# A change to a kernel

A Trainium2 kernel in raw Bass. Each change is traced through the code before it is run; then its result is given, and at the end why.

## The inputs

From the reference program:

~~~python
D_MODEL = 1024
BATCH = 1
SEQ = 512
DEPTH = 1
DEC_BATCH = 8
DEC_SEQ = 4
PAST_LEN = 512
PAGE_SIZE = 128
HEAD_DIM = 64
HEADS_PER_GROUP = 8
GROUP_WINDOWS = (128, 512, 2048)
GROUP_DILATIONS = (1, 4, 16)
N_GROUPS = 3
ATTN_HEADS = N_GROUPS * HEADS_PER_GROUP
ATTN_WIDTH = ATTN_HEADS * HEAD_DIM
ATTN_OUT_WIDTH = HEADS_PER_GROUP * HEAD_DIM
ROPE_THETA = 10000.0
CONV_DIM = D_MODEL
CONV_WIDTH = 31
N_BRANCHES = 2
IN_COLS = 3 * ATTN_WIDTH + 2 * CONV_DIM + N_BRANCHES * D_MODEL
PEER_HEADS = 8
N_KEYS = 128
N_EXPERTS = N_KEYS * N_KEYS
PEER_TOPK = 16
PEER_QDIM = 256
PEER_HALF = PEER_QDIM // 2
PEER_BLOCK = 256
RMS_EPS = 1e-6
LN_EPS = 1e-5
kernel_name = 'conformer_dilated_peer_hybrid_step'
F32 = jnp.float32
_drawn_inputs = setup_inputs
def setup_inputs(seed: int = 0) -> dict:
    key = jax.random.key(seed)
    ks = jax.random.split(key, 24)
    def nrm(k, shape, scale):
        return jax.random.normal(k, shape, F32) * scale
    lens = [min(w, PAST_LEN) for w in GROUP_WINDOWS]
    return {
        'x_prompt': nrm(ks[0], (BATCH, SEQ, D_MODEL), 1.0),
        'x_sample': nrm(ks[1], (DEC_BATCH, DEC_SEQ, D_MODEL), 1.0),
        'cache_kv_g1': nrm(ks[2], (DEPTH, DEC_BATCH, lens[0], 2, HEADS_PER_GROUP, HEAD_DIM), 1.0),
        'cache_kv_g2': nrm(ks[3], (DEPTH, DEC_BATCH, lens[1], 2, HEADS_PER_GROUP, HEAD_DIM), 1.0),
        'cache_kv_g3': nrm(ks[4], (DEPTH, DEC_BATCH, lens[2], 2, HEADS_PER_GROUP, HEAD_DIM), 1.0),
        'state_conv': nrm(ks[5], (DEPTH, DEC_BATCH, CONV_WIDTH - 1, CONV_DIM), 0.5),
        'norm1_w': 1.0 + nrm(ks[6], (DEPTH, D_MODEL), 0.02),
        'w_in': nrm(ks[7], (DEPTH, D_MODEL, IN_COLS), D_MODEL ** -0.5),
        'q_norm_w': 1.0 + nrm(ks[8], (DEPTH, HEAD_DIM), 0.02),
        'k_norm_w': 1.0 + nrm(ks[9], (DEPTH, HEAD_DIM), 0.02),
        'conv_w': nrm(ks[10], (DEPTH, CONV_WIDTH, CONV_DIM), CONV_WIDTH ** -0.5),
        'conv_b': nrm(ks[11], (DEPTH, CONV_DIM), 0.02),
        'conv_ln_g': 1.0 + nrm(ks[12], (DEPTH, CONV_DIM), 0.02),
        'conv_ln_b': nrm(ks[13], (DEPTH, CONV_DIM), 0.02),
        'w_conv_proj': nrm(ks[14], (DEPTH, CONV_DIM, D_MODEL), CONV_DIM ** -0.5),
        'w_attn_proj': nrm(ks[15], (DEPTH, ATTN_OUT_WIDTH, D_MODEL), ATTN_OUT_WIDTH ** -0.5),
        'w_out': nrm(ks[16], (DEPTH, D_MODEL, D_MODEL), D_MODEL ** -0.5),
        'norm2_w': 1.0 + nrm(ks[17], (DEPTH, D_MODEL), 0.02),
        'w_peer_q': nrm(ks[18], (DEPTH, D_MODEL, PEER_HEADS * PEER_QDIM), D_MODEL ** -0.5),
        'peer_sub_keys': nrm(ks[19], (DEPTH, PEER_HEADS, 2, N_KEYS, PEER_HALF), PEER_HALF ** -0.5),
        'expert_u': nrm(ks[20], (DEPTH, N_EXPERTS, D_MODEL), D_MODEL ** -0.5),
        'expert_v': nrm(ks[21], (DEPTH, N_EXPERTS, D_MODEL), PEER_HEADS ** -0.5),
    }
def setup_inputs(seed=0):
    import zlib
    import numpy as np
    out = dict(_drawn_inputs(seed))
    spreads = {}
    factors = {'q_norm_w': 19.938,
     'k_norm_w': 3.663,
     'conv_ln_g': 7.74,
     'conv_ln_b': 12.724,
     'norm2_w': 8.834}
    for name, (base, spread) in spreads.items():
        noise = np.random.default_rng([zlib.crc32(name.encode()), seed]).standard_normal(out[name].shape)
        drawn = base * np.exp(spread * noise) if base else spread * noise
        out[name] = __import__('jax').numpy.asarray(drawn.astype(out[name].dtype))
    for name, factor in factors.items():
        out[name] = (out[name] * factor).astype(out[name].dtype)
    return out
~~~

## The kernel

This version passes the check below. Parts that the changes do not touch are left out, as marked.

~~~python
from contextlib import ExitStack
import numpy as np
import concourse.bass as bass
from concourse import mybir
F32 = mybir.dt.float32
U32 = mybir.dt.uint32
ALU = mybir.AluOpType
ACT = mybir.ActivationFunctionType
AX = mybir.AxisListType.X
P = 128
D = 1024
DC = D // P
SEQ = 512
NT = SEQ // P
# ... lines 15 to 18 left out
HD, HG, NG = 64, 8, 3
GW = HG * HD
AW = NG * GW
HP = HG // 2
QW = NG * P
# ... lines 24 to 73 left out
    half = HD // 2
# ... lines 75 to 101 left out
PAIRS = ((0, 1, NT), (2, 3))
# ... lines 103 to 107 left out
J_ORDER = {0: (0, 1, 2, 3), 1: (0, 1, 2, 3), NT: (0,), 2: (2, 3, 1, 0), 3: (2, 3, 1, 0)}
# ... lines 109 to 114 left out
LAST_OF = {(t, j): BASE[t] + len(J_ORDER[t]) * PER_HEAD * (PH - 1) + PER_HEAD * n + PER_HEAD - 1 for t in STEP_TILES for n, j in enumerate(J_ORDER[t])}
def finishes():
    out = []
    for t in STEP_TILES:
        for b in (0, 1):
            ends = [LAST_OF[t, j] for j in J_ORDER[t] if j // 2 == b]
# ... lines 121 to 123 left out
FIN = finishes()
# ... lines 125 to 131 left out
    of = [f for f, (_, u, c) in enumerate(FIN) if c == b and STEP_TILES.index(u) < STEP_TILES.index(t)]
    return of[-1] if of else None
def slot_before(t, j):
    of = [u for u in STEP_TILES[:STEP_TILES.index(t)] if j in J_ORDER[u]]
# ... lines 136 to 138 left out
RING = 6
# ... lines 140 to 148 left out
RANK = ("mm", "X0", "X1", "XT", "G", "U", "W", "B", "q1", "v", "g", "q3", "q2", "c", "a", "w", "LM", "LV", "Q", "E", "CE", "P", "O", "C", "H", "M", "T", "S", "L1", "LS", "L2", "LN", "LA",
        "MT", "N0", "ND", "NP", "N1", "HT", "k", "SC", "QT", "DS", "DN", "DM", "DT", "DV", "DE", "DH", "uo", "ko", "vo", "hs", "ro", "so", "hl", "kv", "ul")
ORDER = {k: n for n, k in enumerate(RANK)}
def plan():
    units, tasks = [], {}
    def put(tick, task):
        tasks.setdefault(int(tick), []).append(task)
    now, ends = 0, {}
    def use(t, kind, *rest):
        nonlocal now
        n, u = MM[kind], (kind, t, *rest)
        some = [(0, n)] if t == NT else [(k, k + 2) for k in range(0, n, 2)]
        for k in some:
            put(now, ("mm", u, *k))
            now += 1
        ends[u] = now - 1
        return now - 1
    def each(p, kind, *rest):
        units.append((kind, p, *rest))
        for t in PAIRS[p]:
            yield t, use(t, kind, *rest)
    def inputs(t, at):
        put(at, ("X0", t))
# ... lines 172 to 177 stand in the diff
                inputs(t, 4 * n)
            now = 4
        for c in range(4):
            for t, e in each(p, "glu", c):
                put(e + 1, ("G", t, c))
                if p == 0:
# ... lines 184 to 195 left out
        conv_first = now + 2
        free_at = 0
        for hp in range(HP):
# ... lines 199 to 235 left out
            if p == 0 and hp == 2:
                put(now, ("kv", 0))
        first = scored
        for q in range(4):
            for t, e in each(p, "gate", q):
# ... lines 241 to 245 left out
        if p == 0:
            for d, v in ((0, ("DS", 0, 0)), (5, ("DS", 0, 1)), (6, ("DN", 0)), (7, ("DM", 0)), (8, ("DT", 0, 0)), (9, ("DT", 0, 1)), (13, ("DV", 0, 0)),
                         (18, ("DV", 0, 1)), (19, ("DE", 0)), (21, ("DH", 0))):
                put(first + d, v)
            for d, name in ((8, "L1"), (9, "LM"), (10, "LS"), (12, "L2"), (13, "LV"), (14, "LN"), (15, "LA")):
                put(first + d, (name, NT))
            again = max(first + 23, conv_last + 6)
            for d, v in ((0, ("DS", 1, 0)), (5, ("DS", 1, 1)), (6, ("DN", 1)), (7, ("DM", 1)), (8, ("DT", 1, 0)), (9, ("DT", 1, 1)), (13, ("DV", 1, 0)),
                         (18, ("DV", 1, 1)), (19, ("DE", 1)), (21, ("DH", 1))):
                put(again + d, v)
            assert first + 15 < conv_last
        ends["late", p] = max(now, last) + 2
# ... lines 258 to 292 stand in the diff
            put(now + 7, ("hl", 1))
        else:
            now += 7
        ends[p] = now
    return units, [sorted(tasks.get(n, []), key=lambda v: ORDER[v[0]]) for n in range(now)], ends
UNITS, TICKS, ENDS = plan()
UNIT_NO = {s: u for u, s in enumerate(UNITS)}
def in_order(*names):
    return [v for tick in TICKS for v in tick if v[0] in names]
USES = [v[1] for v in in_order("mm") if v[2] == 0]
USE_NO = {u: n for n, u in enumerate(USES)}
NTH = {v: n for name in {v[0] for tick in TICKS for v in tick} for n, v in enumerate(in_order(name))}
XS = [v[1] for v in in_order("M")]
XN = {x: n for n, x in enumerate(XS)}
# ... lines 307 to 317 stand in the diff
def pe_cost(v):
    if v[0] == "mm":
        if v[1][1] == NT:
            return 2.2
        return {"qkv": 0.7}.get(v[1][0], 0.89) * (v[3] - v[2])
    return PE_COST.get(v[0], 0.0)
def step_marks():
    cost = np.array([sum(map(pe_cost, tick)) + 0.1 for tick in TICKS])
    marks = [0] * len(TICKS)
    early = np.cumsum(cost[START + 7:ENDS[0]])
    for n in range(START + 7, ENDS[0]):
        marks[n] = min(16, int(early[n - START - 7] / 3.2))
    lo, hi = marks[ENDS[0] - 1], BASE[2] - LAG
    rest = np.cumsum(cost[ENDS[0]:])
    for n in range(ENDS[0], len(TICKS)):
        marks[n] = lo + int((hi - lo) * rest[n - ENDS[0]] / rest[-1] + 1e-9)
    return marks
MARK = step_marks()
# ... lines 336 to 344 left out
ITEMS = item_list()
# ... lines 346 to 356 left out
    for q, (at, _, _) in enumerate(ITEMS):
# ... lines 358 to 370 left out
        self.no = {k: n for n, k in enumerate(keys)}
# ... lines 372 to 374 left out
        self.count = []
# ... lines 376 to 412 left out
    return Uses(USES, [z_reader(s) for s in USES], 2), Uses(sk, sr, 2), Uses(tk, [READ_BY_A] * len(tk)), Uses(ok, [READ_BY_V] * len(ok))
ZB, SB, TB, OB = bank_uses()
def turn_banks():
    held, before, last = {}, {}, [None, None]
# ... lines 417 to 429 left out
UNIT_WIDTH = {"glu": DC * 512, "qkv": DC * QW, "gate": DC * 512, "cp": DC * 512, "ap": 4 * 512, "wo": DC * 512, "wq": DC * 512}
# ... lines 431 to 456 left out
        first, last = ENDS["conv", p]
# ... lines 458 to 469 left out
    first, last = ENDS["glu", NT, 3] + 3, ENDS["qkv", NT, 2, 0]
# ... lines 471 to 474 left out
def program(nc, a, sc):
    with ExitStack() as ctx:
# ... lines 477 to 480 left out
        def sem(name):
            return ctx.enter_context(nc.semaphore(name))
        def sems(name, n):
            return [sem(f"{name}{j}") for j in range(n)]
        cst = sb("cst", [P, C_W])
        ring = sb("ring", [P, RING, 2 * D])
        wts = sb("wts", [P, 2, DC * 512])
# ... lines 488 to 534 left out
        flat = ring[:, :, :].rearrange("p r d -> p (r d)")
# ... lines 536 to 564 left out
        def squares(k):
            return feat("sq", NT) if k == NT else kvr[:, 2 * D:4 * D].rearrange("p (c t) -> p c t", c=DC)
# ... lines 567 to 577 left out
        def turned_q(t):
            return qpTd if t == NT else hoT[:, t % 2, :, :]
        zb = [ps("z0"), ps("z1")]
        sbk = [ps("s0"), ps("s1")]
        tpb, ob = ps("t"), ps("o")
        acc = [ps("acc0"), ps("acc1")]
# ... lines 584 to 590 stand in the diff
        z_ready, z_free = sem("z_ready"), [sem("z_free_v"), sem("z_free_a")]
        s_ready, s_free = sem("s_ready"), [sem("s_free_v"), sem("s_free_a")]
        tp_ready, tp_free = sem("tp_ready"), sem("tp_free")
        o_ready, o_free = sem("o_ready"), sem("o_free")
        chain, chain_p = sem("chain"), sem("chain_p")
        xsq, xrs, h_ready, pad_ready, sg_ready = sem("xsq"), sem("xrs"), sem("h_ready"), sem("pad_ready"), sem("sg_ready")
        z_sq, z_ss, z_rstd, r_ready, r_out = sem("z_sq"), sem("z_ss"), sem("z_rstd"), sem("r_ready"), {t: sem(f"r_out{t}") for t in (0, 1, NT)}
        v_out, hist_out, hist_in, ub_out = sems("v_out", 2), sems("hist_out", 2), sems("hist_in", 2), sems("ub_out", 2)
        e_ready = sem("e_ready")
        conv_v, conv_d = sem("conv_v"), sem("conv_d")
        taps_in, uh_in, diag_ready = sem("taps_in"), sems("uh_in", 2), sem("diag_ready")
        d_ready, q_ready, std_ready, yn_ready, act_ready = sem("d_ready"), sem("q_ready"), sem("std_ready"), sem("yn_ready"), sem("act_ready")
        mix_ready, n_sq, n_rs, h2_ready, row_out, drow_out = sem("mix_ready"), sem("n_sq"), sem("n_rs"), sem("h2_ready"), sems("row_out", 2), sem("drow_out")
        sco_out, so_out = sems("sco_out", 2), sem("so_out")
        qz_ready, k_in, k_used, d_out = sem("qz_ready"), sems("k_in", 4), sem("k_used"), sem("d_out")
        dm_ready, de_ready, own_ready = sem("dm_ready"), sem("de_ready"), sem("own_ready")
        sco_in, pick_ready, smp_in = sem("sco_in"), sem("pick_ready"), sem("smp_in")
        half_done, top_ready, ex_ready, ig_ready = sem("half_done"), sem("top_ready"), sem("ex_ready"), sem("ig_ready")
        rep_in, xg_in, y_out = sems("rep_in", 4), sems("xg_in", 2), sems("y_out", 2)
        row_in = sems("row_in", RING)
        dot_ready, gel_ready, by_ready, fold_ready = sem("dot_ready"), sem("gel_ready"), sem("by_ready"), sem("fold_ready")
# ... lines 612 to 618 stand in the diff
            return ident[:, SUB * j:SUB * (j + 1)]
        def o_last(p, hp):
            return max(OB.no["O", HG * t + 2 * hp + 1] for t in PAIRS[p] if t != NT) + 1
        def o_phase(p):
            return max(OB.no["O", x] for x in XS if PH_OF[pair(x)[0]] == p) + 1
        def out_last(table, p, hp):
            return max(table[t, hp] for t in PAIRS[p] if (t, hp) in table)
# ... lines 626 to 628 left out
        def bank_free(eng, pool, by_sems, key):
            at = pool.before(key)
            if at is not None:
# ... lines 632 to 635 left out
        def rep_count(t, j):
            return 64 * (1 + sum(j in J_ORDER[u] for u in STEP_TILES[:STEP_TILES.index(t)]))
        sco_at = {v[1:]: i for i, v in enumerate(in_order("SC")) if PH_OF[v[1]] == 0}
        k_at = {v[1:]: i for i, v in enumerate(in_order("k"))}
        dec_done = ("SC", NT, 3)
        block = ctx.enter_context(nc.Block())
        @block.sync
        def _(eng):
# ... lines 644 to 653 stand in the diff
                lo = 0 if g == 0 else P * t
                return a[f"kv{g}p"][0, 0].rearrange("t w h e -> t w (h e)")[lo:lo + P, w, P * hp:P * (hp + 1)]
            def caches(p):
                kind, first = ("k", "v", "k", "v")[p // 2], 4 * (p // 4)
                if p:
                    eng.wait_ge(k_used, p)
                for b4 in range(4):
                    eng.dma_start(kv[:, b4, :], a[f"{kind}_cache"][first + b4][:, HP * CACHED // 2 * (p % 2):HP * CACHED // 2 * (p % 2 + 1)]).then_inc(k_in[b4], 16)
            def load_last_u(c):
                if c >= 2:
                    eng.wait_ge(tp_ready, TB.no["W", c - 2, GROUPS - 2] + 1)
                    eng.wait_ge(s_ready, SB.no["W", c - 2, GROUPS - 1] + 1)
                eng.dma_start(last_u[c % 2], sc["uh"][:, 2 * P * c:2 * P * (c + 1)]).then_inc(uh_in[c % 2], 16)
            def load_scores(q):
                _, t, h = ITEMS[q]
# ... lines 669 to 690 left out
            def load_residual(f):
                _, t, b = FIN[f]
# ... lines 693 to 702 left out
            def store(f):
                _, t, b = FIN[f]
# ... lines 705 to 716 left out
            def steps_upto(last):
                for i in range(done[0], last):
                    if SCORES_AT.get(i, 0) > 1 and PH_OF[ITEMS[SCORES_AT[i]][1]] == 0:
                        load_scores(SCORES_AT[i])
                    for u, j in rep_at.get(i, ()):
                        load_rep(u, j)
                    if i in store_at:
                        store(store_at[i])
                    if i in residual_at:
                        load_residual(residual_at[i])
                done[0] = max(done[0], last)
# ... lines 728 to 732 left out
            eng.dma_start(xd, xs).then_inc(xd_in, 16)
            load(1)
            eng.dma_start(trig, a["trig"]).then_inc(rope_in, 16)
            eng.dma_start(qTs[:, 0:HD], a["q_norm_w"].to_broadcast([P, HD])).then_inc(rope_in, 16)
            eng.dma_start(qTs[:, HD:2 * HD], a["k_norm_w"].to_broadcast([P, HD])).then_inc(rope_in, 16)
            eng.dma_start(cst[:, C_MASK:], a["consts"][:, C_MASK:]).then_inc(rest_in, 16)
# ... lines 739 to 745 stand in the diff
                    eng.wait_ge(tp_ready, TB.no["XT", NT, 1] + 1)
                    eng.dma_start(smp, a["sample_consts"]).then_inc(smp_in, 16)
                    eng.dma_start(a["conv_s"][0][:, 0:PAD - NS, :], a["state_conv"][0][:, NS:PAD, :]).then_inc(so_out, 16)
                for p in range(2):
                    if n == ENDS["late", p]:
                        eng.wait_ge(o_free, o_phase(p))
# ... lines 752 to 755 left out
                        for t in PAIRS[p][0:2]:
                            eng.dma_start(x1s[:, t % 2, :], a["x_prompt"][0, P * t:P * (t + 1), :]).then_inc(late_in, 16)
                        eng.dma_start(w2, a["norm2_w"].to_broadcast([P, D])).then_inc(late_in, 16)
                        if p == 0:
                            eng.dma_start(pt[:, D:D + 2 * P], a["taps"]).then_inc(taps_in, 16)
                            for j in range(2):
                                eng.wait_ge(ub_out[j], max(UB_OUT[i] for i, (t, _) in enumerate(GLU) if i % 2 == j and PH_OF[t] == 0))
# ... lines 763 to 775 left out
                for v in tick:
# ... lines 777 to 797 left out
                    elif v[0] == "vo":
                        t, hp = v[1:]
                        freed(eng, ZB, z_free, ("qkv", t, hp, 2))
                        if t == NT:
                            for g in range(NG):
                                eng.dma_start(kv_rows(g, 1, t, hp), vn[SMP * g:SMP * (g + 1), P * hp:P * (hp + 1)]).then_inc(d_out, 16)
# ... lines 804 to 806 left out
                    elif v[0] == "hs":
                        t, hp = v[1:]
                        eng.wait_ge(tp_free, TB.no["Q", t, hp, 1] + 1)
# ... lines 810 to 823 left out
                    elif v[0] == "ro":
                        t = v[1]
                        eng.wait_ge(h2_ready, NTH["N1", t] + 1)
# ... lines 827 to 850 left out
                if n == ENDS["wo", 0, 1] + 6:
                    eng.wait_ge(tp_ready, TB.no["MT", NT, 1] + 1)
# ... lines 853 to 865 left out
            for t in (2, 3, NT):
                eng.wait_ge(r_out[t if t == NT else t % 2], R_OUT[t, HP - 1])
            eng.wait_ge(d_out, 16 * HP * NG)
            eng.wait_ge(so_out, 16)
        @block.gpsimd
        def _(eng):
# ... lines 872 to 880 left out
            def conv_sample(last):
                out = feat("y", NT).rearrange("p c (b s) -> p c b s", s=NS)
                for tap in range(taps[0], last):
                    w = cw[:, :, tap:tap + 1].unsqueeze(3).to_broadcast([P, DC, NB, NS])
                    win = uS[:, :, :, tap:tap + NS]
                    if tap == 0:
                        eng.wait_ge(tp_free, TB.no["U", NT, 3] + 1)
# ... lines 888 to 896 left out
            def steps_upto(last):
                for i in range(done[0], min(last, STEPS)):
                    t, h, j, s = ST[i]
                    if j == J_ORDER[t][0] and s == 0:
                        q = ITEM_NO[t, h]
                        eng.wait_ge(pick_ready, q + 1)
                    if i >= RING:
                        eng.wait_ge(v_used, i - RING + 1)
                    elif i == 0:
# ... lines 906 to 911 stand in the diff
            eng.memset(uT[:, :, 0:PAD], 0.0).then_inc(pad_ready, 1)
            eng.memset(qzf, 0.0).then_inc(qz_ready, 1)
            for n, tick in enumerate(TICKS):
                if n >= START:
                    steps_upto(MARK[n - 1] + RING)
                for v in tick:
                    if v[0] == "X0":
                        t = v[1]
                        m = tile_rows(t)
                        eng.wait_ge(xsq, NTH[v] + 1)
                        power(xss[0:m, 0, 1:2], xss[0:m, 0, 0:1], m, 1, 1.0 / D).then_inc(xrs, 1)
                    elif v[0] == "q1":
                        t = v[1]
                        m, w = (NG * SMP, 2) if t == NT else (P, 6)
# ... lines 926 to 928 left out
                    elif v[0] == "N0" and v[1] != NT:
                        eng.wait_ge(n_sq, NTH[v] + 1)
                        power(xss[:, 1, 1:2], xss[:, 1, 0:1], P, 1, 1.0 / D).then_inc(n_rs, 1)
                    elif v[0] == "NP":
                        eng.wait_ge(tp_free, TB.no["ND", NT] + 1)
                        power(xss[:, 1, 1:2], xss[:, 1, 0:1], P, 1, 1.0 / D).then_inc(n_rs, 1)
                conv_sample(conv_sample_at(n, TAPS))
            steps_upto(STEPS)
        @block.tensor
        def _(eng):
            def turn(key):
                last = HELD_BEFORE[key]
                if last in TB.no:
                    eng.wait_ge(tp_free, TB.no[last] + 1)
                elif last:
                    eng.wait_ge(o_free, OB.no[last] + 1)
# ... lines 945 to 951 stand in the diff
                elif u == ("cp", t, 0):
                    eng.wait_ge(act_ready, NTH["LA", NT if t == NT else PH_OF[t]] + 1)
                elif u == ("ap", t, 0):
                    if t == NT:
                        eng.wait_ge(tp_free, TB.no["DH", 1] + 1)
                    else:
                        eng.wait_ge(tp_free, TB.no["H", HG * t + HG - 1] + 1)
                elif u == ("wo", t, 0):
                    eng.wait_ge(tp_free, TB.no["MT", t, 1] + 1)
                elif u == ("wq", t, 0):
                    eng.wait_ge(tp_free, TB.no["HT", t, 1] + 1)
            def multiply(u, k0, k1):
                kind, t = u[0], u[1]
                depth = MM[kind]
                if k0 == 0:
                    use_begins(u)
                of = heads_out(t) if kind == "ap" else feat({"cp": "y", "wo": "m", "wq": "h2"}.get(kind, "h"), t)
                rows = buffer(unit_of(u)).rearrange("p (k c) -> p k c", k=depth)
                bank = zb[USE_NO[u] % 2]
# ... lines 971 to 980 left out
                if k1 == depth:
                    mm.then_inc(z_ready, 1)
            def scores(x, r):
                t, hp, _ = pair(x)
                if r == 0:
                    eng.wait_ge(tp_free, TB.no["Q", t, hp, 1] + 1)
                    if t % 2:
                        eng.wait_ge(tp_free, TB.no["Q", t - 1, hp, 1] + 1)
# ... lines 989 to 999 left out
            def weigh(x):
                t, hp, w = pair(x)
                some = blocks_of(t)
                eng.wait_ge(tp_free, TB.no["T", x, turn_groups(t) - 1] + 1)
# ... lines 1004 to 1009 left out
            def sample_scores(bt, half):
                a_, b_ = sbk[SB.bank(("DS", bt, "a"))], sbk[SB.bank(("DS", bt, "b"))]
                if half == 0:
                    bank_free(eng, SB, s_free, ("DS", bt, "a"))
                    bank_free(eng, SB, s_free, ("DS", bt, "b"))
                    eng.wait_ge(tp_free, TB.no["Q", NT, HP - 1, 1] + 1)
# ... lines 1016 to 1025 left out
                mm.then_inc(k_used, 1)
# ... lines 1027 to 1035 left out
            def sample_turn(bt, q):
# ... lines 1037 to 1041 left out
                mm.then_inc(tp_ready, 1)
            def sample_weigh(bt, half):
                if half == 0:
                    turn(("DV", bt))
                    eng.wait_ge(tp_free, TB.no["DT", bt, 1] + 1)
# ... lines 1047 to 1056 left out
                mm.then_inc(k_used, 1)
                if half:
                    eng.wait_ge(k_used, 4 * bt + 4)
                    eng.sem_inc(o_ready, 1)
            def shift(c, k):
# ... lines 1062 to 1078 left out
                mm.then_inc(s_ready if k % 2 else tp_ready, 1)
            def convolve(c, m):
                turn(("C", c, m))
                eng.wait_ge(diag_ready, 2 * c + m + 1)
                eng.wait_ge(tp_free, TB.no["W", c, 4 * m + 2] + 1)
# ... lines 1084 to 1097 left out
            def copy_rows(n, t, j):
                if n:
                    eng.wait_ge(rep_ready, n)
                else:
                    eng.wait_ge(h2_ready, NTH["N1", 3] + 1)
# ... lines 1103 to 1109 left out
            def steps_upto(last):
                for i in range(done[0], last):
                    if i in TAIL_PICKS:
                        spread(TAIL_PICKS[i])
                    for made in MADE.get(i, ()):
                        copy_rows(*made)
                    t, h, j, s = ST[i]
                    b, col = j // 2, 256 * (j % 2)
                    if h == 0 and s == 0 and J_ORDER[t].index(j) % 2 == 0:
                        f = fin_before(t, b)
                        if f is not None:
                            eng.wait_ge(y_ready, f + 1)
                        eng.matmul(acc[b][:, :], zeros, cst[:, 0:512], start=True, stop=False)
                        if t in PAIRS[1]:
                            eng.wait_ge(h2_ready, NTH["N1", t] + 1)
                            for k in (2 * b, 2 * b + 1):
                                for c in range(QUAD):
                                    eng.matmul(acc[b][SUB * c:SUB * (c + 1), 256 * (k % 2):256 * (k % 2) + 256], own_rows(k), x1s[:, t % 2, 256 * c:256 * (c + 1)], start=False, stop=False)
                    eng.wait_ge(fold_ready, i + 1)
                    for c in range(QUAD):
                        mm = eng.matmul(acc[b][SUB * c:SUB * (c + 1), col:col + 256], fold[:, i % 4, :], ring[:, i % RING, D + 256 * c:D + 256 * (c + 1)],
                                        start=False, stop=(i == FIN[FIN_NO[t, b]][0]))
                    mm.then_inc(v_used, 1)
                done[0] = max(done[0], last)
            eng.wait_ge(c_in, 32)
            for n, tick in enumerate(TICKS):
                if n == ENDS["glu", 0, 3]:
                    eng.wait_ge(rest_in, 16)
                for v in tick:
                    if v[0] == "mm":
                        multiply(*v[1:])
                    elif v[0] == "XT":
# ... lines 1142 to 1148 left out
                        mm.then_inc(tp_ready, 1)
                    elif v[0] == "U":
# ... lines 1151 to 1161 left out
                        mm.then_inc(tp_ready, 1)
                    elif v[0] == "Q":
# ... lines 1164 to 1172 left out
                        mm.then_inc(tp_ready, 1)
# ... lines 1174 to 1176 left out
                    elif v[0] == "T":
# ... lines 1178 to 1183 left out
                        mm.then_inc(tp_ready, 1)
# ... lines 1185 to 1192 left out
                    elif v[0] == "H":
                        turn(v)
                        eng.wait_ge(o_free, OB.no["O", v[1]] + 1)
                        eng.transpose(held(v)[:, 0:P], ho[:, :], ident).then_inc(tp_ready, 1)
# ... lines 1197 to 1215 left out
                    elif v[0] == "MT":
# ... lines 1217 to 1224 left out
                        mm.then_inc(tp_ready, 1)
                    elif v[0] == "ND":
                        turn(v)
                        eng.wait_ge(n_sq, NTH["N0", NT] + 1)
                        for c in range(QUAD):
                            mm = eng.matmul(held(v)[SMP * c:SMP * (c + 1), 0:1], cst[:, C_FOLD:C_FOLD + SMP], xss[:, 1, 0:1], start=True, stop=True)
                        mm.then_inc(tp_ready, 1)
                    elif v[0] == "HT":
                        t, q = v[1:]
                        turn(v)
                        eng.wait_ge(h2_ready, NTH["N1", t] + 1)
# ... lines 1236 to 1240 left out
                        mm.then_inc(tp_ready, 1)
                    elif v[0] == "QT":
# ... lines 1243 to 1250 left out
                        mm.then_inc(tp_ready, 1)
                    elif v[0] == "SC":
# ... lines 1253 to 1255 left out
                        eng.wait_ge(tp_free, TB.no["QT", t, j] + 1)
# ... lines 1257 to 1268 left out
                    elif v[0] == "DH":
# ... lines 1270 to 1274 left out
                        mm.then_inc(tp_ready, 1)
# ... lines 1276 to 1278 left out
        def _(eng):
# ... lines 1280 to 1284 left out
            def steps_upto(last):
                for i in range(done[0], min(last, STEPS)):
                    t, h, j, s = ST[i]
                    if j == J_ORDER[t][0] and s == 0:
                        eng.wait_ge(pick_ready, ITEM_NO[t, h] + 1)
                    if i >= 2:
                        eng.wait_ge(fold_ready, i - 1)
                    eng.activation(by_pick[:, i % 2, :], cst[:, C_FOLD:C_FOLD + SUB], ACT.Copy, scale=picks(i, 1)).then_inc(by_ready, 1)
                    eng.wait_ge(dot_ready, i + 1)
                    if i >= 4:
                        eng.wait_ge(v_used, i - 3)
                    eng.activation(gel[:, i % 4:i % 4 + 1], dots[:, i % 4:i % 4 + 1], ACT.Gelu).then_inc(gel_ready, 1)
                    eng.wait_ge(gel_ready, i + 1)
                    eng.wait_ge(by_ready, i + 1)
                    eng.activation(fold[:, i % 4, :], by_pick[:, i % 2, :], ACT.Copy, scale=gel[:, i % 4:i % 4 + 1]).then_inc(fold_ready, 1)
                    for n, u, k in MADE.get(i, ()):
                        eng.wait_ge(rep_made, n + 1)
                        eng.wait_ge(dot_ready, slot_before(u, k) + 1)
                        for w in range(2):
                            ins = eng.activation(rep[:, k, 512 * w:512 * (w + 1)], zb[w][:, :], ACT.Copy)
                        ins.then_inc(rep_ready, 1)
                    for q, p in PARTS.get(i, ()):
                        if p == 4:
                            head_exp(q)
                done[0] = max(done[0], last)
            def turned(key, to, of, **kw):
                eng.wait_ge(tp_ready, TB.no[key] + 1)
# ... lines 1312 to 1314 left out
            for n, tick in enumerate(TICKS):
                if n == ENDS["glu", 0, 3]:
                    eng.wait_ge(rest_in, 16)
                for v in tick:
# ... lines 1319 to 1330 left out
                    elif v[0] == "XT":
                        t, q = v[1:]
                        m = tile_rows(t)
                        eng.wait_ge(tp_ready, TB.no[v] + 1)
                        if v == ("XT", 0, 0):
                            eng.wait_ge(c_in, 32)
                        if t == 2:
                            eng.wait_ge(z_ready, USE_NO["wo", 1, 1] + 1)
# ... lines 1339 to 1342 left out
                    elif v[0] == "G":
                        t, c = v[1:]
                        u, i = USE_NO["glu", t, c], NTH[v]
                        eng.wait_ge(z_ready, u + 1)
                        if i >= 2:
                            s = GLU[i - 2]
                            if s[0] in PAIRS[1]:
                                eng.wait_ge(tp_ready, TB.no["W", s[1], GROUPS - 2] + 1)
                                eng.wait_ge(s_ready, SB.no["W", s[1], GROUPS - 1] + 1)
                            else:
                                eng.wait_ge(tp_ready, TB.no["U", *s] + 1)
# ... lines 1354 to 1376 left out
                    elif v[0] == "q1":
# ... lines 1378 to 1380 left out
                        eng.wait_ge(z_ready, u + 1)
# ... lines 1382 to 1398 left out
                    elif v[0] == "v":
                        t, hp = v[1:]
                        u = USE_NO["qkv", t, hp, 2]
                        eng.wait_ge(z_ready, u + 1)
                        if t == NT:
                            eng.activation(vn[0:NG * SMP, P * hp:P * (hp + 1)], zb[u % 2][0:NG * SMP, 0:P], ACT.Copy).then_inc(z_free[READ_BY_A], 1)
# ... lines 1405 to 1415 left out
                    elif v[0] == "Q":
                        t, hp, ty = v[1:]
                        if t == NT:
                            src = held(v)[:, 0:NG * SMP]
                            if ty == 0:
                                eng.wait_ge(qz_ready, 1)
                                eng.wait_ge(tp_ready, TB.no[v] + 1)
# ... lines 1423 to 1452 left out
                    elif v[0] == "H":
                        t, hp, _ = pair(v[1])
                        turned(v, hoT[:, t % 2, hp, :], held(v)[:, 0:P])
                    elif v[0] == "g":
                        t, q = v[1:]
                        p, u = PH_OF[t], USE_NO["gate", t, q]
                        eng.wait_ge(z_ready, u + 1)
                        if t == NT:
                            eng.wait_ge(conv_d, TAPS)
                        elif q == 0:
                            eng.wait_ge(r_ready, 2 * HP * (3 if p == 0 else 5))
                        elif q == 1:
                            for s in PAIRS[p]:
                                if s != NT:
                                    eng.wait_ge(r_out[s % 2], R_OUT[s, HP - 1])
                                    eng.wait_ge(tp_ready, TB.no["Q", s, HP - 1, 1] + 1)
# ... lines 1469 to 1514 left out
                    elif v[0] == "k":
                        t, j = v[1:]
                        u = USE_NO["wq", t, j]
                        eng.wait_ge(z_ready, u + 1)
# ... lines 1519 to 1522 left out
                    elif v[0] == "QT":
                        t, j = v[1:]
                        if j:
                            eng.wait_ge(s_ready, SB.no["SC", t, j - 1] + 1)
# ... lines 1527 to 1548 left out
                    elif v[0] == "DT":
                        bt, q = v[1:]
                        if q == 0:
                            eng.wait_ge(conv_d, TAPS)
                            if bt:
                                eng.wait_ge(o_ready, OB.no["DV", 0] + 1)
                            turned(v, ptd[:, 0:4, :], four(v, 4, P))
                        else:
                            eng.wait_ge(tp_ready, TB.no[v] + 1)
                            eng.activation(ptd[:, 4:6, :], four(v, 2, P), ACT.Copy)
                            eng.activation(ptd[0:NG * SMP, 6, :], held(v)[0:NG * SMP, 2 * P:3 * P], ACT.Copy).then_inc(tp_free, 1)
# ... lines 1560 to 1568 left out
        def _(eng):
            count = [0]
            def link(ins):
                count[0] += 1
                ins.then_inc(chain, 1)
                eng.wait_ge(chain, count[0])
# ... lines 1575 to 1586 left out
            def conv_upto(p, last):
                for step in range(conv_done[p], last):
# ... lines 1589 to 1591 left out
                    if rest == 0:
                        for t in PAIRS[p][0:2]:
                            eng.wait_ge(tp_free, TB.no["U", t, unit] + 1)
# ... lines 1595 to 1609 left out
            def scores_of(q, p):
                _, t, h = ITEMS[q]
# ... lines 1612 to 1630 left out
            def candidates(q, p):
                m = P
                flat = cand[0:m, :, :].rearrange("p a b -> p (a b)")
# ... lines 1634 to 1665 left out
            def place(q):
                _, t, h = ITEMS[q]
# ... lines 1668 to 1697 left out
            def steps_upto(last):
                for i in range(done[0], min(last, STEPS)):
                    t, h, j, s = ST[i]
                    if h == 0 and s == 0:
                        if t in PAIRS[1]:
                            eng.wait_ge(rep_ready, MADE_NO[t, j] + 1)
                        else:
                            eng.wait_ge(rep_in[j], rep_count(t, j))
                    eng.wait_ge(row_in[i % RING], 16 * (i // RING + 1))
                    if i >= 4:
                        eng.wait_ge(gel_ready, i - 3)
                    u = ring[:, i % RING, 0:D]
                    eng.tensor_tensor_reduce(u, u, rep[:, j, :], 1.0, 0.0, ALU.mult, ALU.add, dots[:, i % 4:i % 4 + 1]).then_inc(dot_ready, 1)
                    for q, p in PARTS.get(i, ()):
                        part(q, p)
                    if i - 2 in TAIL_PICKS:
                        place(TAIL_PICKS[i - 2])
                    if i in finish_at:
                        finish(finish_at[i])
                done[0] = max(done[0], last)
            for n, tick in enumerate(TICKS):
                if n == ENDS["glu", 0, 3]:
                    eng.wait_ge(rest_in, 16)
                for v in tick:
# ... lines 1722 to 1730 left out
                    elif v[0] == "B":
                        c, m = v[1:]
                        if c == 0:
                            eng.wait_ge(taps_in, 16)
                            for t in PAIRS[0][0:2]:
                                eng.wait_ge(tp_ready, TB.no["MT", t, 1] + 1)
# ... lines 1737 to 1742 left out
                    elif v[0] == "CE":
# ... lines 1744 to 1746 left out
                        if j == 0:
                            eng.wait_ge(z_ready, USE_NO["wq", 1, 3] + 1)
# ... lines 1749 to 1773 left out
                    elif v[0] == "q3":
# ... lines 1775 to 1780 left out
                        if hp:
                            eng.wait_ge(tp_ready, TB.no["Q", t, hp - 1, ty] + 1)
# ... lines 1783 to 1786 left out
                    elif v[0] == "S":
                        x, r = v[1:]
                        t, y = pair(x)[0], XN[x]
                        first, some = rounds(t)[r]
# ... lines 1791 to 1793 left out
                        if r == 0 and y >= 2:
                            eng.wait_ge(tp_ready, TB.no["T", XS[y - 2], turn_groups(pair(XS[y - 2])[0]) - 1] + 1)
# ... lines 1796 to 1890 left out
                        signal(eng.scalar_tensor_tensor(out=own.rearrange("p (h e) -> p h e", h=HG), in0=held(("DV", bt))[:, :].rearrange("p (h e) -> p h e", h=HG), scalar=drd[:, bt:bt + 1],
                                                        in1=smp[:, K_HEAD:K_HEAD + HG].unsqueeze(2).to_broadcast([P, HG, HD]), op0=ALU.mult, op1=ALU.mult), own_ready, bt + 1)
# ... lines 1893 to 1910 left out
def laid_out(x):
    w_in = by_partition(x["w_in"][0])
# ... lines 1913 to 1954 left out
~~~

## The check

Each version is built for the chip and then run in the instruction-level simulator with its race detector on. The run must end, and the outputs must be finite and agree with the reference within bounds. A version can fail by a data race, a semaphore race, a deadlock, NaN or inf, wrong values, a read of memory that it has not written, or a refusal by the build. The simulator fills memory that was never written with NaN and refuses most reads of bytes that still belong to an earlier tile. The race detector takes semaphore waits and drains, with what follows from them, as order. Queue order serves between TensorE's matmuls and transposes, except in the row-tile case below; on another engine it does not order a compute instruction's write after an earlier compute instruction's read, whatever the distance. It also counts as data races, when nothing orders them, two engines on one PSUM bank and 32-partition quadrant, reads included; two matmuls from different row tiles of one tiling mode into one bank and quadrant; and two Pool instructions in which different Q7 cores both read or both write the same 16 partitions, the cores being counted from each operand's start partition. A wait on an engine's compute instruction covers its earlier compute instructions. Most reads of SBUF or PSUM bytes last written under another tensor's name are refused, padding included.

## Change 1, to the kernel above

~~~diff
--- before.py
+++ after.py
@@ -172,6 +172,28 @@
         put(at + 1, ("X1", t))
         put(at + 2, ("XT", t, 0))
         put(at + 3, ("XT", t, 1))
+    def behind_ap(t, half, e):
+        put(e + 1, ("a", t, half))
+        put(e + 2, ("MT", t, half))
+    def behind_wo(t, j, e):
+        put(e + 1, ("w", t, j))
+        if j == 0:
+            return
+        put(e + 2, ("N0", t))
+        s = 2 if t == NT else 0
+        if t == NT:
+            put(e + 3, ("ND", t))
+            put(e + 4, ("NP", t))
+        put(e + 3 + s, ("N1", t))
+        put(e + 4 + s, ("ro", t))
+        put(e + 4 + s, ("HT", t, 0))
+        put(e + 5 + s, ("HT", t, 1))
+    def behind_wq(t, j, e):
+        put(e + 1, ("k", t, j))
+        put(e + 2, ("QT", t, j))
+        put(e + 4, ("SC", t, j))
+        put(e + 5, ("so", t, j))
+    after = {"ap": behind_ap, "wo": behind_wo, "wq": behind_wq}
     for p in range(2):
         if p == 0:
             for n, t in enumerate(PAIRS[0]):
@@ -258,35 +280,33 @@
         for half in range(2):
             for t, e in each(p, "cp", half):
                 put(e + 1, ("c", t, half))
-        for half in range(2):
+        late = []
+        if p == 0:
+            units += [("ap", 0, 0), ("ap", 0, 1), ("wo", 0, 0), ("wo", 0, 1), ("wq", 0, 0), ("wq", 0, 1)]
+            late = [("ap", 0, 0), ("ap", 0, 1), ("ap", 1, 0), ("ap", NT, 0), ("wo", 0, 0), ("ap", 1, 1), ("wo", 0, 1), ("ap", NT, 1), ("wo", 1, 0), ("wo", NT, 0),
+                    ("wq", 0, 0), ("wo", 1, 1), ("wo", NT, 1), ("wq", 0, 1), ("wq", 1, 0), ("wq", NT, 0), ("wq", 1, 1), ("wq", NT, 1)]
+        for kind, t, j in late:
+            if (kind, t, j) == ("wq", 0, 0):
+                now = max(now, ends["wo", 0, 1] + 6)
+            e = use(t, kind, j)
+            after[kind](t, j, e)
+        if p == 0:
+            inputs(2, now)
+        for half in range(2 if p else 0):
             for t, e in each(p, "ap", half):
-                put(e + 1, ("a", t, half))
-                put(e + 2, ("MT", t, half))
+                after["ap"](t, half, e)
         assert p or again + 21 < ends["ap", NT, 0]
-        now += 1
-        for j in range(2):
-            for t, e in each(p, "wo", j):
-                put(e + 1, ("w", t, j))
-                if j == 0:
-                    continue
-                put(e + 2, ("N0", t))
-                s = 2 if t == NT else 0
-                if t == NT:
-                    put(e + 3, ("ND", t))
-                    put(e + 4, ("NP", t))
-                put(e + 3 + s, ("N1", t))
-                put(e + 4 + s, ("ro", t))
-                put(e + 4 + s, ("HT", t, 0))
-                put(e + 5 + s, ("HT", t, 1))
-        now = ends["wo", PAIRS[p][0], 1] + 6
-        for j in range(4):
+        if p:
+            now += 1
+            for j in range(2):
+                for t, e in each(p, "wo", j):
+                    after["wo"](t, j, e)
+            now = ends["wo", PAIRS[p][0], 1] + 6
+        for j in range(0 if p else 2, 4):
             for t, e in each(p, "wq", j):
-                put(e + 1, ("k", t, j))
-                put(e + 2, ("QT", t, j))
-                put(e + 4, ("SC", t, j))
-                put(e + 5, ("so", t, j))
-            if p == 0 and j in (1, 2):
-                inputs(j + 1, now)
+                after["wq"](t, j, e)
+            if p == 0 and j == 2:
+                inputs(3, now)
         ends["conv", p] = (conv_first, conv_last)
         if p == 0:
             put(now + 7, ("hl", 0))
@@ -307,11 +327,23 @@
 GLU = [v[1:] for v in in_order("G")]
 QK = [v[1:] for v in in_order("q1")]
 QK_NO = {s: e for e, s in enumerate(QK)}
+IN_RING = {UNIT_NO["ap", 0, 0]: (3, 1), UNIT_NO["ap", 0, 1]: (2, 1), UNIT_NO["wq", 0, 0]: (4, 2)}
+WTS_SLOT, WTS_BEFORE, WTS_LOAD = {}, {}, {}
+def weight_homes():
+    last, count = [None, None], [0, 0]
+    for u in range(len(UNITS)):
+        if u not in IN_RING:
+            s = sum(count) % 2
+            WTS_SLOT[u], WTS_BEFORE[u], WTS_LOAD[u] = s, last[s], count[s]
+            last[s], count[s] = u, count[s] + 1
+weight_homes()
 def unit_of(u):
     return UNIT_NO[(u[0], PH_OF[u[1]], *u[2:])]
 def last_use(n):
     s = UNITS[n]
     return USE_NO[(s[0], PAIRS[s[1]][-1], *s[2:])]
+RING_FROM = {UNIT_NO["ap", 0, 0]: next(n for n, some in enumerate(TICKS) if ("DT", 1, 1) in some), UNIT_NO["ap", 0, 1]: next(n for n, some in enumerate(TICKS) if ("DV", 1, 1) in some),
+             UNIT_NO["wq", 0, 0]: next(n for n, some in enumerate(TICKS) if ("DH", 1) in some)}
 def tick_phase(n):
     return 0 if n < ENDS[0] else 1
 START = ENDS["wq", 0, 0] + 8
@@ -584,7 +616,7 @@
         ident, ones, zeros = cst[:, C_ID:C_ID + P], cst[:, C_ONE:C_ONE + P], cst[:, C_ZERO:C_ZERO + P]
         cw, cb, n1 = vec[:, :, 0:TAPS], vec[:, :, TAPS], vec[:, :, TAPS + 1]
         lng, lnb = vec[:, :, TAPS + 2], vec[:, :, TAPS + 3]
-        w_in = sems("w_in", 2)
+        w_in, w_ring_in = sems("w_in", 2), {u: sem(f"w_ring_in{r}") for u, (r, _) in IN_RING.items()}
         rest_in = sem("rest_in")
         c_in, rope_in, xd_in, left_in, late_in, dlate_in = (sem(n) for n in ("c_in", "rope_in", "xd_in", "left_in", "late_in", "dlate_in"))
         x_in = sems("x_in", 2)
@@ -612,7 +644,10 @@
         v_used, y_ready = sem("v_used"), sem("y_ready")
         rep_made, rep_ready = sem("rep_made"), sem("rep_ready")
         def buffer(u):
-            return wts[:, u % 2, 0:UNIT_WIDTH[UNITS[u][0]]]
+            if u in IN_RING:
+                r, n = IN_RING[u]
+                return flat[:, 2 * D * r:2 * D * (r + n)]
+            return wts[:, WTS_SLOT[u], 0:UNIT_WIDTH[UNITS[u][0]]]
         def held(key):
             return (tpb, ob)[HELD[key]]
         def own_rows(j):
@@ -644,10 +679,18 @@
             xs, ys = a["x_sample"].rearrange("b s d -> (b s) d"), a["y_s"].rearrange("b s d -> (b s) d")
             def load(u):
                 kind, p = UNITS[u][:2]
-                if u >= 2:
-                    eng.wait_ge(z_ready, last_use(u - 2) + 1)
+                if u in IN_RING:
+                    if kind == "ap":
+                        eng.wait_ge(tp_ready, TB.no["DT", 1, 1] + 1)
+                        if UNITS[u][2]:
+                            eng.wait_ge(k_used, 4)
+                    else:
+                        eng.wait_ge(tp_ready, TB.no["DH", 1] + 1)
+                        eng.wait_ge(d_out, 16 * HP * NG)
+                elif WTS_BEFORE[u] is not None:
+                    eng.wait_ge(z_ready, last_use(WTS_BEFORE[u]) + 1)
                 n = {"glu": lambda c: c, "qkv": lambda hp, ty: 3 * hp + ty}.get(kind, lambda j: j)(*UNITS[u][2:])
-                eng.dma_start(buffer(u), a["w_" + kind][n]).then_inc(w_in[u % 2], 16)
+                eng.dma_start(buffer(u), a["w_" + kind][n]).then_inc(w_ring_in[u] if u in IN_RING else w_in[WTS_SLOT[u]], 16)
             def kv_rows(g, w, t, hp):
                 if t == NT:
                     return a[f"kv{g}s"][0].rearrange("b s w h e -> (b s) w (h e)")[:, w, P * hp:P * (hp + 1)]
@@ -739,7 +782,7 @@
             eng.dma_start(rpf[:, 0:DC * NB * (PAD + NS)], a["state_t"]).then_inc(left_in, 16)
             loaded = 2
             for n, tick in enumerate(TICKS):
-                while loaded < len(UNITS) and ENDS[USES[last_use(loaded - 2)]] < n:
+                while loaded < len(UNITS) and (RING_FROM[loaded] if loaded in IN_RING else ENDS[USES[last_use(WTS_BEFORE[loaded])]]) < n:
                     load(loaded)
                     loaded += 1
                 if n == ENDS["glu", 0, 3]:
@@ -906,6 +949,9 @@
                         eng.wait_ge(tp_ready, TB.no["DH", 1] + 1)
                         eng.wait_ge(d_out, 16 * HP * NG)
                         eng.wait_ge(r_out[NT], R_OUT[NT, HP - 1])
+                        eng.wait_ge(z_ready, USE_NO["ap", NT, 1] + 1)
+                    elif i == 4:
+                        eng.wait_ge(z_ready, USE_NO["wq", NT, 0] + 1)
                     eng.indirect_dma_start(ring[:, i % RING, :], None, a["expert_uv"], bass.IndirectOffsetOnAxis(picks(i, 0).bitcast(U32), 0)).then_inc(row_in[i % RING], 16)
                 done[0] = max(done[0], last)
             link(eng.memset(half_m[:, :], -0.5))
@@ -945,7 +991,10 @@
             def use_begins(u):
                 kind, t = u[0], u[1]
                 n = unit_of(u)
-                eng.wait_ge(w_in[n % 2], 16 * (n // 2 + 1))
+                if n in IN_RING:
+                    eng.wait_ge(w_ring_in[n], 16)
+                else:
+                    eng.wait_ge(w_in[WTS_SLOT[n]], 16 * (WTS_LOAD[n] + 1))
                 bank_free(eng, ZB, z_free, u)
                 if u == ("glu", t, 0):
                     eng.wait_ge(tp_free, TB.no["XT", t, 1] + 1)
~~~

### Trace

1. The hunks in order.
- `plan`: adds `behind_ap`, `behind_wo`, `behind_wq`. Phase 0 now uses the hand-made order `late`. Its units are appended as ap 0, ap 1, wo 0, wo 1, wq 0, wq 1. `inputs(2)` and `inputs(3)` move.
- Tables: `IN_RING` puts ap 0 in ring slot 3, ap 1 in slot 2, and wq 0 in slots 4 and 5. `WTS_SLOT`, `WTS_BEFORE` and `WTS_LOAD` number the other units; `RING_FROM` gives load ticks.
- Semaphores: `w_ring_in`, one per ring unit.
- `buffer`: a ring view or a `wts` slot.
- `load` on sync: new waits on `tp_ready`, `k_used`, `d_out`; the load loop has a new gate.
- Pool `steps_upto`: one wait more at i = 0 and a new one at i = 4.
- `use_begins` on PE: picks the semaphore by home.

2. Sizes and legality. `ring` is [P, 6, 2048], so `flat` has 12288 columns. The ap width is 4*512 = 2048, one slot: slot 3 is 6144:8192 and slot 2 is 4096:6144. The wq width is 8*512 = 4096: slots 4 and 5 are 8192:12288. All lie inside the tensor and match `rearrange("p (k c) -> p k c", k=depth)` with depth 4 or 8. No SBUF is added.

3. Weight semaphores. `weight_homes` uses `sum(count) % 2`, which alternates over the units outside the ring. The first two take slots 0 and 1 with no predecessor, so `loaded = 2` still fits. A unit's load adds 16 to `w_in[slot]`, and its first use waits 16 * (`WTS_LOAD` + 1). The load waits for the last use of the previous tenant, which limits each slot to one load in flight. A ring unit is loaded once and waits 16 on its own semaphore. These counts close.

4. Last uses. `last_use` takes the last tile of `PAIRS[0]`, which is NT. In `late`, (ap, NT, 0) follows (ap, 0, 0) and (ap, 1, 0). The same holds for ap 1, wo 0, wo 1, wq 0 and wq 1: NT is last in each. The release rule therefore holds in the new order.

5. Does the load of ap 1 wait for enough? `load` waits for `tp_ready` of ("DT", 1, 1), then `eng.wait_ge(k_used, 4)`. Each call of `sample_scores` and `sample_weigh` adds 1 to `k_used`, so bt 0 ends at 4 and bt 1 at 8, as `eng.wait_ge(k_used, 4 * bt + 4)` confirms. DT(1, 1) comes after DV(0, 1) on PE, so the wait for 4 adds nothing. `RING_FROM` names the tick of DV(1, 1), but a tick only places the instruction on sync's queue. If slot 2 holds something that DV(1, 1) reads, this load races it. The lines that lay out the sample buffers within the ring are left out, so this stays possible and not proven.

6. Pool's release of the ring. Steps 0 to 3 write slots 0 to 3, and i = 0 waits for `USE_NO["ap", NT, 1]`, the last reader of both ap units. Steps 4 and 5 write the wq home, and i = 4 waits for `USE_NO["wq", NT, 0]`, the last reader of wq 0. As data order both are right. The question is whether Pool can afford to stop there.

7. Ticks around START. `START = ENDS["wq", 0, 0] + 8` is unchanged. Call that end E. `use` gives a prompt tile of depth 8 four ticks and an NT use one tick.
- `late` after (wq, 0, 0): (wo, 1, 1) ends at E+4 and (wo, NT, 1) at E+5.
- (wq, 0, 1) then ends at E+9, (wq, 1, 0) at E+13 and (wq, NT, 0) at E+14.
- From `behind_wo` for NT, j = 1, e = E+5: N0 at E+7, ND at E+8, NP at E+9, N1 at E+10, HT at E+11 and E+12.

Thus NP for the sample tile falls one tick after START = E+8.

8. Pool's program at tick E+8. The loop runs `steps_upto(MARK[n - 1] + RING)` before the tick's own tasks. `MARK` is filled only from START + 7, so `MARK[E+7]` is 0 and the bound is 6. `done[0]` is 0, so i = 0 to 5 are emitted here, including i = 4. Neither `i >= RING` nor `i == 0` holds for i = 4, so the new branch is taken and Pool waits for `z_ready` to show that (wq, NT, 0) has finished. NP, with its `power(...)` and `.then_inc(n_rs, 1)`, is emitted at E+9, behind that wait on the same queue.

9. Can (wq, NT, 0) finish without NP?
- `use_begins` has, for ("wq", t, 0), `eng.wait_ge(tp_free, TB.no["HT", t, 1] + 1)`.
- HT on PE has `eng.wait_ge(h2_ready, NTH["N1", t] + 1)`.
- N1 makes the normalised row of the sample. The ND matmul folds the squares, and NP turns them into the reciprocal root and raises `n_rs`.

N1's body is left out, but NP is the only sample-tile producer of that factor: the Pool branch for N0 excludes it by `v[1] != NT`. The plan also puts N1 directly after NP.

The cycle is Pool's i = 4 → (wq, NT, 0) → HT NT → N1 NT → NP → behind Pool's i = 4.

10. Could something break the cycle? A Pool stop at i = 0 on `pick_ready` would only come sooner and still leave NP behind. The `z_ready` count cannot be met by another use: `USE_NO["wq", NT, 0] + 1` needs that many completed multiplies, and PE issues them in order. In the code before, every wo use, NT included, preceded the wq uses, so Pool had NP ahead of i = 4, which had no such wait. Raising N0 NT earlier would not help, since NP itself is the blocked instruction.

11. Remaining places. For i = 0, ap NT 1 precedes (wo, 0, 1) on PE and needs no Pool work from E+8 on, so that wait is safe. The wq ring load waits for DH(1) and for all of `d_out`; the wait at i = 0 names the same two for the gather. The `max(now, ends["wo", 0, 1] + 6)` leaves room for HT of tile 0.

12. Weighing. The deadlock follows from printed ticks and queue order and occurs on every schedule. The weak `k_used` wait may be a data race earlier in the run, but it depends on a buffer placement that is not printed. The forecast is a hang: Pool waits for the first sample wq multiply while holding back the NP that this multiply needs.

Verdict before the run: it deadlocks (chance of passing: 4 in 100).

### Result

The version failed with a data race.

~~~text
RaceCondition: Single-core race (core 0)
WRITE(ring) without proper synchronization with prior op WRITE(ring) that updates k_in2 to 128, but this WRITE only waited on k_in2 >= 112. Both are SDMA packets (numbered per (queue, engine) ring, over the whole run, in the order their producers registered them): prior is packets on HWDGE queue of SP (qSPDynamicHW) engines 0,1,2,3,4,5,6,7,8,9,10,11,12,13,14,15 (#166 on engine 0); current is packets on HWDGE queue of SP (qSPDynamicHW) engines 0,1,2,3,4,5,6,7,8,9,10,11,12,13,14,15 (#168 on engine 0): same ring (engine 0), but no packet from #166 up to (not including) #168 carries DMB or WB, and [cut]
Prior Instruction I-294 :  SP DMACopy out=[dt.float32@ring_set+3072:[[12288, 128], [1, 1536]]] in=[dt.float32@in_v_cache_set+2360832:[[3072, 128], [1, 1536]]] queue=qSPDynamicHW mode=Copy oob_is_err=True cce_op=AluOpType.bypass single_packet=False ant_dge_precooked=True  update:S[k_in2]+=16
Current Instruction I-298 :  SP DMACopy wait:S[k_used]>=4 out=[dt.float32@ring_set+4096:[[12288, 128], [1, 2048]]] in=[dt.float32@in_w_ap_set+262144:[[2048, 128], [1, 2048]]] queue=qSPDynamicHW mode=Copy oob_is_err=True cce_op=AluOpType.bypass single_packet=False ant_dge_precooked=True  update:S[w_ring_in2]+=16
~~~

## Trying a fix

Step 5 found it: I-294 fills ring columns 3072:4608 (`k_in2` to 128, p = 7), I-298 fills 4096:6144 after `k_used` 4; DV(1,1) makes it 8. Also mended: the cycle of steps 8 and 9, and `r_out[NT]`, which Pool awaits but `load` omits.

~~~diff
--- before.py
+++ after.py
@@ -681,8 +681,9 @@
                 kind, p = UNITS[u][:2]
                 if u in IN_RING:
+                    eng.wait_ge(r_out[NT], R_OUT[NT, HP - 1])
                     if kind == "ap":
                         eng.wait_ge(tp_ready, TB.no["DT", 1, 1] + 1)
                         if UNITS[u][2]:
-                            eng.wait_ge(k_used, 4)
+                            eng.wait_ge(k_used, 8)
                     else:
                         eng.wait_ge(tp_ready, TB.no["DH", 1] + 1)
@@ -959,5 +960,5 @@
             eng.memset(qzf, 0.0).then_inc(qz_ready, 1)
             for n, tick in enumerate(TICKS):
-                if n >= START:
+                if n >= max(START, ENDS["wo", NT, 1] + 5):
                     steps_upto(MARK[n - 1] + RING)
                 for v in tick:
~~~

Count 8 follows DV(1,1), whose matmuls waited for the last cache loads. The old assertion puts DV(1,1) before the first use of ap 1, so this wait closes no cycle. Pool now emits NP at E+9 and its first gathers at E+10, before `MARK` asks for a step. The `r_out[NT]` stores belong to the earlier qkv stage. Other sample buffers in slots 3 to 5 are not printed and may still race with the ring loads. Chance of passing: 66 in 100.

The patched version passed the check.

The pass confirms the final count in the load of ap 1; the patched version was not run on a chip. It cures the race. No run showed the deadlock or tested a hunk alone. The `r_out[NT]` wait is a guess at left-out buffers and may be surplus. Given up: Pool's first gathers at E+8. To mend: `again + 21 < ends["ap", NT, 0]` is two ticks looser in the new order. By itself it therefore does not put DV(1,1) before the first use of ap 1, as the try said. It still admits DV(1,1) in the very tick in which (ap, 0, 1) begins, and there "mm" ranks first, so the wait for 8 would close a cycle. That this does not happen here is shown by the pass and not by the assertion.

## Why change 1 failed

Writes of DMAs on one queue are not ordered among themselves, even within one ring; on SP's queue, as here, only a wait on completion, or on something that follows it, orders them. The race report and the Trainium skill's page on DMA agree. Before the change ap 1 lay in `wts`, and the gathers into the ring waited for DH(1). A chip could be harmed: cache data could land over weights, or weights over values that DV(1, 1) still has to read.

The trace in hindsight. Step 12 went wrong. It ranked the deadlock first and said of the `k_used` wait only that it "may be a data race", although step 5 had found that "the wait for 4 adds nothing". Step 5 asked only about reads by DV(1, 1); it never looked at the write by `caches(7)` on the same queue. `RING_FROM` ties ap 1 alone to ("DV", 1, 1), and the extra `k_used` wait is for that unit alone. Both point to cache data in slot 2. That load also comes before (ap, 0, 1), hence before any wq multiply, so the race had to be met ahead of the hang. Step 11 also has an order wrong: in `late`, (ap, NT, 1) stands after (wo, 0, 1), not before it. Its conclusion holds, since (ap, NT, 1) still comes before (wq, 0, 0) and so needs no Pool work from E+8 on.

The deadlock of steps 7 to 10 recounts correctly: START is E+8, NP is at E+9, and `MARK[n - 1] + RING` is 6. No run shows it. The patched version removes that cycle: `max(START, ENDS["wo", NT, 1] + 5)` is E+10, so Pool emits NP before any gather.

To carry over. When a DMA load is moved into memory that earlier DMA loads fill, on the same queue or another, it must be ordered after the completion of every earlier load on those bytes and after the last read of what they brought. Here the consumer's count of 8 gives both. A wait on a semaphore for no more than the same queue has already waited for on it adds no order, as long as the semaphore is not cleared or lowered in between.
